# A change to a kernel

A Trainium2 kernel in raw Bass. Each change is traced through the code before it is run; then its result is given, and at the end why.

## The inputs

From the reference program:

~~~python
D_MODEL = 1024
BATCH = 1
SEQ = 256
DEPTH = 2
MEM_LEN = 256
HEAD_DIM = 64
N_SELF_HEADS = 12
N_KV_HEADS_SWA = 3
N_CROSS_HEADS = 4
SWA_WINDOW = 128
BLOCK = 128
ROPE_THETA = 10000.0
D_FF = 3584
N_EXPERTS = 8
TOP_K = 2
RMS_EPS = 1e-6
N_MIXERS = 2
MAX_START = 4096
SELF_W = N_SELF_HEADS * HEAD_DIM
KV_W_SWA = N_KV_HEADS_SWA * HEAD_DIM
CROSS_W = N_CROSS_HEADS * HEAD_DIM
IN_W_SWA = SELF_W + 2 * KV_W_SWA + CROSS_W
IN_W_SB = 3 * SELF_W + CROSS_W
MIX_W = SELF_W + CROSS_W
kernel_name = "hybrid_swa_stickbreak_memx_moe"
_drawn_inputs = setup_inputs
def setup_inputs(seed: int = 0) -> dict:
    key = jax.random.key(seed)
    ks = jax.random.split(key, 32)
    f32 = jnp.float32
    def nrm(k, shape, fan_in):
        return jax.random.normal(k, shape, f32) * (fan_in ** -0.5)
    def gain(k):
        return 1.0 + 0.05 * jax.random.normal(k, (D_MODEL,), f32)
    x = jax.random.normal(ks[0], (BATCH, SEQ, D_MODEL), f32)
    mem = jax.random.normal(ks[1], (BATCH, MEM_LEN, D_MODEL), f32)
    start = jax.random.randint(ks[2], (BATCH, 1), 0, MAX_START, dtype=jnp.int32)
    positions = start + jnp.arange(SEQ, dtype=jnp.int32)[None, :]
    return {
        "x": x,
        "mem": mem,
        "positions": positions,
        "l0_attn_pre_g": gain(ks[3]),
        "l0_mem_g": gain(ks[4]),
        "l0_w_in": nrm(ks[5], (D_MODEL, IN_W_SWA), D_MODEL),
        "l0_w_mem_kv": nrm(ks[6], (D_MODEL, 2 * CROSS_W), D_MODEL),
        "l0_sinks": 0.5 * jax.random.normal(ks[7], (N_SELF_HEADS,), f32),
        "l0_w_out": nrm(ks[8], (MIX_W, D_MODEL), MIX_W),
        "l0_attn_post_g": gain(ks[9]),
        "l0_ffn_pre_g": gain(ks[10]),
        "l0_w_gate": nrm(ks[11], (D_MODEL, D_FF), D_MODEL),
        "l0_w_up": nrm(ks[12], (D_MODEL, D_FF), D_MODEL),
        "l0_w_down": nrm(ks[13], (D_FF, D_MODEL), D_FF),
        "l0_ffn_post_g": gain(ks[14]),
        "l1_attn_pre_g": gain(ks[15]),
        "l1_mem_g": gain(ks[16]),
        "l1_w_in": nrm(ks[17], (D_MODEL, IN_W_SB), D_MODEL),
        "l1_w_mem_kv": nrm(ks[18], (D_MODEL, 2 * CROSS_W), D_MODEL),
        "l1_w_out": nrm(ks[19], (MIX_W, D_MODEL), MIX_W),
        "l1_attn_post_g": gain(ks[20]),
        "l1_ffn_pre_g": gain(ks[21]),
        "l1_w_router": nrm(ks[22], (D_MODEL, N_EXPERTS), D_MODEL),
        "l1_w_gate": nrm(ks[23], (N_EXPERTS, D_MODEL, D_FF), D_MODEL),
        "l1_w_up": nrm(ks[24], (N_EXPERTS, D_MODEL, D_FF), D_MODEL),
        "l1_w_down": nrm(ks[25], (N_EXPERTS, D_FF, D_MODEL), D_FF),
        "l1_ffn_post_g": gain(ks[26]),
    }
def setup_inputs(seed=0):
    import zlib
    import numpy as np
    out = dict(_drawn_inputs(seed))
    spreads = {}
    factors = {'l1_mem_g': 8.0}
    for name, (base, spread) in spreads.items():
        noise = np.random.default_rng([zlib.crc32(name.encode()), seed]).standard_normal(out[name].shape)
        drawn = base * np.exp(spread * noise) if base else spread * noise
        out[name] = __import__('jax').numpy.asarray(drawn.astype(out[name].dtype))
    for name, factor in factors.items():
        out[name] = (out[name] * factor).astype(out[name].dtype)
    return out
~~~

## The kernel

This version passes the check below. Parts that the changes do not touch are left out, as marked.

~~~python
from contextlib import ExitStack
import concourse.bass as bass
from concourse import mybir
P = 128
D = 1024
KD = D // P
S = 256
NT = S // P
HD = 64
NH = 12
NKV = 3
NC = 4
# ... lines 13 to 19 left out
CAP = 96
MAX_OVER = 2 * S // (CAP + 1)
MAX_JOBS = NE + MAX_OVER
NJ = MAX_JOBS + 1
# ... lines 24 to 53 left out
I32 = mybir.dt.int32
# ... lines 55 to 68 left out
G = 32
NGRP = CAP // G
QUAD = P // G
FB_E = (1536, 2048)
FF_E = (0, 1536)
# ... lines 74 to 78 left out
        self.at = {}
# ... lines 80 to 82 left out
        self.at[label] = (bank, n + 1)
        return self.drained[bank], n
    def full(self, label):
        bank, n = self.at[label]
        return self.filled[bank], n
    def empty(self, label):
        bank, n = self.at[label]
# ... lines 90 to 94 left out
def trunk(nc, t):
    with ExitStack() as ctx:
        def sb(name, shape, dt=F32):
            return ctx.enter_context(nc.sbuf_tensor(name, shape, dt))
        def sem(name):
            return ctx.enter_context(nc.semaphore(name))
        with ExitStack() as low:
# ... lines 102 to 104 left out
            x_hi = low.enter_context(nc.sbuf_tensor("x_hi", [P, KD, S], F32R))
            x_lo = low.enter_context(nc.sbuf_tensor("x_lo", [P, KD, S], F32R))
        with ExitStack() as low:
            whole = [low.enter_context(nc.sbuf_tensor(f"whole_{n}", [P, NT, D], F32R)) for n in ("hi", "lo")]
# ... lines 109 to 111 left out
        hres = sb("hres", [P, NT, D])
        memb = sb("memb", [P, NT, D])
        xn = sb("xn", [P, NT, D])
        reg_a = sb("reg_a", [P, 2 * D])
        reg_b = sb("reg_b", [P, 2 * D])
        mixT = sb("mixT", [P, KD, S])
        gains = sb("gains", [P, NG, D])
        with ExitStack() as low:
            work = low.enter_context(nc.sbuf_tensor("work", [P, 5632], F32))
        sb("work_below", [P, 5120])
        late = sb("late", [P, 512], F32R)
        ident = sb("ident", [P, P])
# ... lines 124 to 130 left out
        iota_i = work[:, 0:P].bitcast(I32)
        before = work[:, P:2 * P]
        band = work[:, 2 * P:4 * P]
# ... lines 134 to 137 left out
        pos_i = sb("pos_i", [P, NT], I32)
# ... lines 139 to 145 left out
        NU = 2 * (NKV + 1) * NT
        nmax = sb("nmax", [P, NU, 4])
# ... lines 148 to 150 left out
        wr = sb("wr", [P, KD, NE])
# ... lines 152 to 169 left out
        row_i = sb("row_i", [P, NT, 2], I32)
        last_f = sb("last_f", [P, 1])
        job_f = sb("job_f", [P, MAX_OVER + 2])
        job_i = sb("job_i", [P, MAX_OVER + 2], I32)
        entry = sb("entry", [P, NT, 2, 4], I32)
# ... lines 175 to 184 stand in the diff
        xT = reg_b[:, :].rearrange("p (k s) -> p k s", k=KD)
        probs = reg_a[:, :].rearrange("p (u b h k) -> p u b h k", u=2, b=2, h=2)
        probsT0 = reg_b[:, :].rearrange("p (u b h k q) -> p u b h k q", u=2, b=2, h=2, k=2)
# ... lines 188 to 193 left out
        qT = work[:, 0:1536].rearrange("p (c s) -> p c s", c=6)
        kT = work[:, 1536:3072].rearrange("p (c s) -> p c s", c=6)
        v = work[:, 3072:4608].rearrange("p (t c) -> p t c", t=NT)
        kmT = work[:, 4608:5120].rearrange("p (c s) -> p c s", c=2)
        vm = work[:, 5120:5632].rearrange("p (t c) -> p t c", t=NT)
        qcT = mixT[:, 6:8, :]
        kdup = mixT[:, 0:3, :].rearrange("p k s -> p (k s)").rearrange("p (t g u c) -> p t g u c", t=NT, g=NKV, u=2)
        act0 = work[:, 0:1024].rearrange("p (t c) -> p t c", t=2)
        hid0 = work[:, 1024:3072].rearrange("p (u t c) -> p u t c", u=2, t=NT)
        act_e = memb[:, :, :].rearrange("p t d -> p (t d)")
# ... lines 204 to 212 stand in the diff
        pick_at = work[:, 2048:2304].rearrange("p (t s) -> p t s", t=NT)
        pickT = late[:, 0:2 * P].rearrange("p (t s) -> p t s", t=NT)
        ident_r = late[:, 2 * P:3 * P]
        y_parts = [x[:, :, :].rearrange("p u c -> p (u c)") for x in (h_hi, h_lo)]
        zeros = xn[:, 0, :]
        y_sb = work[:, 4096:5120]
        part0, part1 = xn, memb
# ... lines 220 to 225 stand in the diff
            if layer == 0 and i < NKV:
                return u, layer, i, tt, qT, kT, (0, (tt + 1) * P), v, 0
            return u, layer, i, tt, qcT, kmT, (0, MEM), vm, 0
# ... lines 229 to 232 left out
        def bank(b, lo=0, hi=512):
            return psum[:, b, lo:hi]
# ... lines 235 to 248 left out
        act_chain, dve_chain, pool_chain = sem("act_chain"), sem("dve_chain"), sem("pool_chain")
# ... lines 250 to 261 left out
        moved, table_back, table_ok = sem("moved"), sem("table_back"), sem("table_ok")
        rows_in, index_ok = sem("rows_in"), sem("index_ok")
        zeros_ok, cleared, pick_last_ok = sem("zeros_ok"), sem("cleared"), sem("pick_last_ok")
# ... lines 265 to 268 left out
        eaten, x_full = sem("eaten"), sem("x_full")
        gate_out, up_out, turned_ok = sem("gate_out"), sem("up_out"), sem("turned_ok")
        y_out, y_low_ok, y_mid, y_rows = sem("y_out"), sem("y_low_ok"), sem("y_mid"), sem("y_rows")
        picked_ok, pickT_ok = sem("picked_ok"), sem("pickT_ok")
        bk = Banks(filled, drained)
        def cols(w, lo, hi):
            w = w.rearrange("(k p) n -> p k n", p=P)
            return [w[:, 4 * half:4 * half + 4, lo:hi] for half in range(2)]
# ... lines 277 to 290 left out
        for lo, hi in IN0:
            loads += cols(t["l0_w_in"], lo, hi)
        for lo in (0, 512):
            loads += cols(t["l0_w_out"], lo, lo + 512)
# ... lines 295 to 306 left out
        loads += [cols(t["l1_w_out"], lo, lo + 512)[half] for half in range(2) for lo in (0, 512)]
        PRE = len(loads)
        assert PRE % RAW == 0 and NPC % RAW == 0 and NPC % CUT == 0
        class Piece:
# ... lines 311 to 314 left out
            def source(self, e):
                lo, hi = FF_E[self.blk], FF_E[self.blk] + FB_E[self.blk]
                if self.kind == "d":
                    c = FB_E[self.blk] // P
# ... lines 319 to 325 stand in the diff
        ring_at = 0
        for kind, blk in (("g", 0), ("u", 0), ("g", 1), ("u", 1), ("d", 0), ("d", 1)):
            for i in range(FB_E[blk] // P // 2 if kind == "d" else KD):
                width = 2 * D if kind == "d" else FB_E[blk]
# ... lines 330 to 348 left out
        def cut0_parts(i):
            lo, hi = CUT0_COLS[i]
            return [x[:, CUT0_SLOT[i], lo:hi] for x in (w_hi, w_lo)]
        def cut0_raw(i):
            lo, hi = CUT0_COLS[i]
            return raw[:, (2 + i) % RAW, 0:hi - lo]
# ... lines 355 to 370 left out
        def _(pe):
            n_raw = [0]
            class Block:
# ... lines 374 to 381 left out
                def at(self, k, lo, hi):
                    return raw_at(self.n + k // 4, 4, self.w)[:, k % 4, lo:hi]
# ... lines 384 to 485 left out
            def scores(u, layer, i, tt, q, k, keys):
                lo, hi = keys
# ... lines 488 to 878 left out
            for tt in range(NT):
# ... lines 880 to 882 left out
                for k in range(KD):
                    ins = pe.matmul(bank(0, tt * NE, (tt + 1) * NE), xT[:, k, tt * P:(tt + 1) * P],
                                    wr[:, k, :], start=(k == 0), stop=(k == KD - 1))
# ... lines 886 to 898 left out
            pe.wait_ge(rows_ok, NT)
            pe.wait_ge(pick_ok, 1)
            for hf in range(2):
                begin(("pre-gather", hf), 4 + hf)
# ... lines 903 to 909 stand in the diff
            last_job = pe.value_load(job_i[0:1, MAX_OVER + 1:MAX_OVER + 2], min_val=NE - 1, max_val=MAX_JOBS - 1)
            for b in range(8):
                pe.wait_ge(drained[b], bk.count[b])
            def expert_job(j, last):
# ... lines 914 to 917 left out
                def expert_cols(kind, blk):
                    w = FB_E[blk] // QUAD
                    b0 = 0 if kind == "g" else NGRP
                    for k in range(KD):
# ... lines 922 to 928 stand in the diff
                def expert_down(blk):
                    pe.wait_ge(turned_ok, 2 * j + blk + 1)
                    h = turned_e[blk].rearrange("p (g c s) -> p g c s", g=NGRP, s=G)
                    n = FB_E[blk] // P // 2
                    for i in range(n):
                        x = landed("d", blk, i).rearrange("p (c n) -> p c n", c=2)
                        first, final = blk == 0 and i == 0, blk == 1 and i == n - 1
                        for c in range(2):
                            for q, (hf, g) in enumerate(((0, 0), (0, 1), (0, 2), (1, 0))):
                                pe.matmul(psum[G * q:G * q + G, 6, :], h[:, g, 2 * i + c, :],
                                          x[:, c, hf * 512:(hf + 1) * 512], start=(first and c == 0),
                                          stop=(final and c == 1), skip_group_check=True)
                        for q, (g, c) in enumerate(((1, 0), (2, 0), (1, 1), (2, 1))):
# ... lines 942 to 954 stand in the diff
                    for tt in range(NT):
                        ins = pe.transpose(bank(0, tt * P, (tt + 1) * P), pick_last[:, tt, :], ident[:, :])
                    ins.then_inc(x_full, 1)
                pe.wait_ge(picked_ok, j + 1)
                expert_cols("g", 0)
                expert_cols("u", 0)
                pe.wait_ge(gate_out, 2 * j + 1)
                expert_cols("g", 1)
                pe.wait_ge(up_out, 2 * j + 1)
                expert_cols("u", 1)
                pe.wait_ge(y_out, j + 1)
                pe.wait_ge(y_mid, j + 1)
# ... lines 967 to 974 stand in the diff
                pe.wait_ge(pickT_ok, 1)
                def others(tt, first):
                    pe.wait_ge(whole_lo, tt + 1)
# ... lines 978 to 985 left out
                def own(tt, first):
                    for hf in range(2):
                        b, cs = 2 + 2 * tt + hf, slice(hf * 512, (hf + 1) * 512)
                        pe.wait_ge(y_hi_ok, hf + 1)
                        pe.matmul(bank(b), pickT[0:CAP, tt, :], y_parts[0][0:CAP, cs],
                                  start=first, stop=False, skip_group_check=True)
                        pe.wait_ge(y_lo_ok, hf + 1)
                        ins = pe.matmul(bank(b), pickT[0:CAP, tt, :], y_parts[1][0:CAP, cs],
# ... lines 994 to 1006 left out
        def _(act):
            links = [0]
            def link(ins):
                links[0] += 1
                ins.then_inc(act_chain, 1)
                act.wait_ge(act_chain, links[0])
            def copy(label, out, src, scale=None):
                act.wait_ge(*bk.full(label))
                act.activation(out, src, ACT.Copy, scale=1.0 if scale is None else scale)\
                    .then_inc(bk.empty_sem(label), 1)
            def square_sum(norm, tt, out, src):
                act.activation(out, src, ACT.Square, accum_out=ssq[:, norm, tt:tt + 1]).then_inc(summed, 1)
            def drain_turned(tag, dst, tiles=range(NT)):
                for tt in tiles:
                    label = (tag, tt, 0)
                    copy(label, dst[:, 0:4, tt * P:(tt + 1) * P],
                         bank(bk.at[label][0]).rearrange("p (c s) -> p c s", c=4))
            def exps(u, i, layer, nk):
# ... lines 1025 to 1031 left out
                for b in range(2):
                    for s2 in range(2):
                        h = 2 * s2 + b
                        ins = act.activation(probs[:, u % 2, b, s2, 0:K], bank(2 * (u % 2) + b, s2 * K, (s2 + 1) * K),
                                             ACT.Exp, scale=SCALE, bias=nmax[:, u, h:h + 1],
                                             accum_out=psum_e[:, u, h:h + 1])
                    ins.then_inc(bk.empty_sem(("s", u, b)), 1)
            def turned_probs(u, nk):
                copy(("pT", u, 0), probsT(u)[:, 0, :, 0:nk, :],
                     bank(4).rearrange("p (h k q) -> p h k q", h=2, k=2)[:, :, 0:nk, :])
            def mixed(u, i, tt):
                copy(("o", u), mixT[:, 2 * i:2 * i + 2, tt * P:(tt + 1) * P],
# ... lines 1044 to 1063 left out
            def raise_part(label, out, src):
                act.wait_ge(*bk.full(label))
                act.activation(out, src, ACT.Copy).then_inc(part_hi, 1)
            def cut_high(m, n, round_no, free):
# ... lines 1068 to 1070 left out
                act.activation(w_hi[:, m % CUT, :], raw[:, n % RAW, :], ACT.Copy).then_inc(hi_ok, 1)
# ... lines 1072 to 1074 left out
            def cut_high_in(i):
# ... lines 1076 to 1079 left out
                act.activation(cut0_parts(i)[0], cut0_raw(i), ACT.Copy).then_inc(hi_ok, 1)
# ... lines 1081 to 1089 left out
            act.activation(ones_r, ones[0:1, :], ACT.Copy).then_inc(row_hi, 1)
            act.wait_ge(gain_row_in[PRE0], 16)
            act.activation(row_parts[0], gains[0:1, PRE0, :], ACT.Copy).then_inc(row_hi, 1)
# ... lines 1093 to 1163 left out
            def cut_high1st(i):
# ... lines 1165 to 1167 left out
                act.activation(cut1_parts(i)[0], raw[:, n % RAW, cut1_cols(i)], ACT.Copy).then_inc(hi_ok, 1)
# ... lines 1169 to 1181 left out
            def log_terms(*pairs):
                for p in pairs:
# ... lines 1184 to 1187 left out
                    ins = act.activation(soft[:, p % 2, :, :], psum[:, 2 * (p % 2):2 * (p % 2) + 2, 0:384], ACT.Abs)
# ... lines 1189 to 1206 left out
            copy(("qcT", 1), qcT, bank(4).rearrange("p (c s) -> p c s", c=2))
            copy(("v1b", 0), v[:, 0, 512:768], bank(6, 0, 256))
# ... lines 1209 to 1218 left out
            copy(("v1a", 0), v[:, 0, 0:512], bank(6))
# ... lines 1220 to 1245 left out
            def drain_rows(tt):
                for hf in range(2):
                    label = ("f1T", tt, hf)
                    copy(label, xT[:, 4 * hf:4 * hf + 4, tt * P:(tt + 1) * P],
# ... lines 1250 to 1256 left out
            for tt in range(NT):
                act.wait_ge(rstd_ok, NORM_COUNT[FPRE1, tt])
                act.activation(rows[:, tt, :], xn[:, tt, :], ACT.Copy, scale=rstd[:, FPRE1, tt:tt + 1])\
# ... lines 1260 to 1266 stand in the diff
            last_job = act.value_load(job_i[0:1, MAX_OVER + 1:MAX_OVER + 2], min_val=NE - 1, max_val=MAX_JOBS - 1)
            def others_high(tt):
                act.wait_ge(whole_in[tt], 16)
                act.activation(whole[0][:, tt, :], part0[:, tt, :], ACT.Copy).then_inc(whole_hi, 1)
            def expert_job(j, last):
                def gate(blk):
                    w = FB_E[blk] // QUAD
                    act.wait_ge(eaten, NJP * j + piece_at["g", blk, KD - 1] + 1)
                    if blk == 1:
                        act.wait_ge(up_out, 2 * j + 1)
                    act.activation(act_e[:, 0:NGRP * w].rearrange("p (g c) -> p g c", g=NGRP),
# ... lines 1278 to 1295 stand in the diff
                act.activation(y_low[G:2 * G, :], psum[2 * G:3 * G, 7, :], ACT.Copy)
                act.activation(y_low[2 * G:3 * G, :], psum[3 * G:4 * G, 7, :], ACT.Copy)
                act.activation(y_sb[0:G, 512:1024], psum[3 * G:4 * G, 6, :], ACT.Copy).then_inc(y_low_ok, 1)
                act.activation(y_sb[0:CAP, 0:512], psum[0:CAP, 6, :], ACT.Copy,
                               scale=gate_of[0:CAP, bass.ds(j, 1)]).then_inc(y_out, 1)
                if last:
                    act.wait_ge(y_out, j + 2)
                    for hf in range(2):
# ... lines 1304 to 1306 left out
                        act.activation(y_parts[0][0:CAP, cs], y_sb[0:CAP, cs], ACT.Copy).then_inc(y_hi_ok, 1)
# ... lines 1308 to 1312 left out
            for tt in range(NT):
                act.wait_ge(back_full, 2 * tt + 2)
                square_sum(FPOST1, tt, spare[:, tt, :],
                           psum[:, 2 + 2 * tt:4 + 2 * tt, :].rearrange("p a b -> p (a b)"))
        @block.vector
        def _(dve):
            links = [0]
            def link(ins):
                links[0] += 1
                ins.then_inc(dve_chain, 1)
                dve.wait_ge(dve_chain, links[0])
            def copy(label, out, src, scale=None):
                dve.wait_ge(*bk.full(label))
                ins = dve.tensor_copy(out, src) if scale is None else \
                    dve.tensor_scalar(out, src, scale, None, ALU.mult)
                ins.then_inc(bk.empty_sem(label), 1)
# ... lines 1329 to 1333 left out
            def scale_rows(norm, tt, out, src):
                gain_here(norm, tt)
                inverse_rms(norm, tt)
                ins = dve.scalar_tensor_tensor(out=out, in0=src, scalar=rstd[:, norm, tt:tt + 1],
                                               in1=gains[:, norm % NG, :], op0=ALU.mult, op1=ALU.mult)
                ins.then_inc(scaled, 1)
                dve.wait_ge(scaled, NORM_COUNT[norm, tt])
            def drain_turned(tag, dst, tiles=range(NT)):
                for tt in tiles:
                    label = (tag, tt, 1)
                    copy(label, dst[:, 4:8, tt * P:(tt + 1) * P],
                         bank(bk.at[label][0]).rearrange("p (c s) -> p c s", c=4))
            def add_normed(norm, tt, out, src):
                dve.tensor_tensor(out[:, tt, :], src, gains[:, norm % NG, :], ALU.mult).then_inc(scaled, 1)
                dve.wait_ge(scaled, NORM_COUNT[norm, tt])
                inverse_rms(norm, tt)
                dve.scalar_tensor_tensor(out=hres[:, tt, :], in0=out[:, tt, :], scalar=rstd[:, norm, tt:tt + 1],
                                         in1=hres[:, tt, :], op0=ALU.mult, op1=ALU.add).then_inc(added, 1)
            def post_norm(norm, tt, labels, out):
# ... lines 1353 to 1355 left out
                add_normed(norm, tt, out, psum[:, at:at + 2, :].rearrange("p a b -> p (a b)"))
# ... lines 1357 to 1360 left out
            def row_max(u, layer, i, tt, nk):
# ... lines 1362 to 1364 left out
                src = psum[:, 2 * (u % 2):2 * (u % 2) + 2, 0:2 * K].rearrange("p b (h k) -> p b h k", h=2)
                link(dve.tensor_reduce(nmax[:, u, :].rearrange("p (h b) -> p b h", b=2), src, AX.X, ALU.max))
                if layer == 0 and i < NKV:
                    link(dve.scalar_tensor_tensor(out=nmax[:, u, :], in0=nmax[:, u, :], scalar=-SCALE,
                                                  in1=nsinks[:, 4 * i:4 * i + 4], op0=ALU.mult, op1=ALU.min))
                    dve.tensor_tensor(esink[:, u, :], nmax[:, u, :], sinks[:, 4 * i:4 * i + 4], ALU.add)\
                        .then_inc(max_ok, 1)
                else:
                    dve.tensor_scalar(nmax[:, u, :], nmax[:, u, :], -SCALE, None, ALU.mult).then_inc(max_ok, 1)
# ... lines 1374 to 1415 left out
            def cut_rest_in(i):
                dve.wait_ge(hi_ok, i + 1)
                hi, lo = cut0_parts(i)
                dve.tensor_tensor(lo, cut0_raw(i), hi.bitcast(F32), ALU.subtract).then_inc(lo_ok, 1)
            def scale_first(norm, src):
# ... lines 1421 to 1423 left out
                for tt in range(NT):
                    inverse_rms(norm, tt)
                    dve.scalar_tensor_tensor(out=xn[:, tt, :], in0=src[:, tt, :], scalar=rstd[:, norm, tt:tt + 1],
                                             in1=psum[:, b:b + 2, :].rearrange("p a b -> p (a b)"), op0=ALU.mult,
                                             op1=ALU.mult).then_inc(scaled, 1)
# ... lines 1429 to 1510 left out
            for i, (kind, b, half) in enumerate(pieces):
# ... lines 1512 to 1517 left out
                if kind == "u":
# ... lines 1519 to 1521 left out
                    dve.tensor_tensor(hid0[:, b % 2, tt, :].rearrange("p (c q) -> p q c", c=CB),
                                      act0[:, tt, :].rearrange("p (q c) -> p q c", c=CB),
                                      bank(bk.at[label][0]).rearrange("p (q c) -> p q c", c=CB),
                                      ALU.mult).then_inc(bk.empty_sem(label), 1)
# ... lines 1526 to 1528 left out
            def cut_rest1st(i):
                n = cut1_load(i)
                dve.wait_ge(hi_ok, BASE1 + i + 1)
                hi, lo = cut1_parts(i)
                dve.tensor_tensor(lo, raw[:, n % RAW, cut1_cols(i)], hi.bitcast(F32), ALU.subtract).then_inc(lo_ok, 1)
# ... lines 1534 to 1568 left out
            def stick_low(p):
                hi, lo = mix1(p, slice(0, S))
# ... lines 1571 to 1614 left out
            def gain_rows(norm, tt, n_added):
                gain_here(norm, tt)
                dve.wait_ge(added, n_added + tt + 1)
                dve.tensor_tensor(xn[:, tt, :], hres[:, tt, :], gains[:, norm % NG, :], ALU.mult).then_inc(scaled, 1)
# ... lines 1619 to 1631 left out
            link(dve.tensor_tensor(mask2[:, :, :, :],
                                   iota_s[:, 0:NE].unsqueeze(1).unsqueeze(1).to_broadcast((P, NT, 2, NE)),
                                   top_i[:, :, 0:2].unsqueeze(3).to_broadcast((P, NT, 2, NE)), ALU.is_equal))
            dve.tensor_tensor(chosen_b[:, :, :], mask2[:, :, 0, :], mask2[:, :, 1, :], ALU.add)\
                .then_inc(chosen_ok, 1)
            link(dve.tensor_tensor(chosen[:, :, :], mask2[:, :, 0, :], mask2[:, :, 1, :], ALU.add))
# ... lines 1638 to 1640 left out
            dve.tensor_tensor(gate2[:, :, 0:1], gate2[:, :, 0:1], rstd[:, FPRE1, :].unsqueeze(2), ALU.mult)\
# ... lines 1642 to 1644 left out
            dve.scalar_tensor_tensor(out=rank[:, :, :], in0=bank(5, 0, NT * NE).rearrange("p (t e) -> p t e", t=NT),
                                     scalar=1.0, in1=chosen[:, :, :], op0=ALU.add, op1=ALU.mult)\
# ... lines 1647 to 1652 left out
            link(dve.tensor_scalar(slot_of[:, :, :], rank[:, :, :], -1.0, None, ALU.add))
            link(dve.tensor_scalar(over[:, 1, :], over[:, 0, :], float(CAP), None, ALU.is_gt))
            link(dve.scalar_tensor_tensor(out=over[:, 3, :], in0=over[:, 0, :], scalar=float(2 * CAP),
                                          in1=over[:, 1, :], op0=ALU.is_gt, op1=ALU.add))
            link(dve.tensor_tensor_scan(over[:, 2, :], ones[:, 0:NE], over[:, 3, :], 0.0, ALU.mult, ALU.add))
            for c in range(2):
                dve.tensor_scalar(job_f[:, MAX_OVER + c:MAX_OVER + c + 1], over[:, 2, NE - 1:NE], float(NE - c), None,
                                  ALU.add)
            link(dve.tensor_tensor(over_sel[:, :, :], over[:, 2, :].unsqueeze(1).to_broadcast((P, MAX_OVER, NE)),
# ... lines 1662 to 1668 stand in the diff
            link(dve.reciprocal(gate2[:, :, 2:3], gate2[:, :, 2:3]))
            link(dve.tensor_tensor(gate2[:, :, 3:4], gate2[:, :, 1:2], gate2[:, :, 2:3], ALU.mult))
            dve.tensor_copy(entry[:, :, :, 2:3].bitcast(F32), gate2[:, :, 2:4].unsqueeze(3))
            dve.wait_ge(slots_ok, 1)
            for tt in range(NT):
                for c in range(2):
                    ins = dve.scalar_tensor_tensor(out=junk8[:, 0:NE], in0=slot_of[:, tt, :], scalar=1.0,
                                                   in1=mask2[:, tt, c, :], op0=ALU.mult, op1=ALU.mult,
# ... lines 1677 to 1685 left out
            def expert_job(j, last):
                def hidden(blk):
                    w = FB_E[blk] // QUAD
                    x = hid_e[:, 0:NGRP * w]
                    if blk == 1:
                        dve.wait_ge(turned_ok, 2 * j + 1)
                    dve.wait_ge(gate_out, 2 * j + blk + 1)
                    dve.wait_ge(eaten, NJP * j + piece_at["u", blk, KD - 1] + 1)
                    dve.tensor_tensor(x.rearrange("p (g c r) -> p g c r", g=NGRP, r=G),
                                      act_e[:, 0:NGRP * w].rearrange("p (g r c) -> p g c r", g=NGRP, r=G),
                                      psum[:, NGRP:2 * NGRP, 0:w].rearrange("p g (r c) -> p g c r", r=G),
                                      ALU.mult).then_inc(up_out, 1)
                    dve.wait_ge(up_out, 2 * j + blk + 1)
# ... lines 1699 to 1704 stand in the diff
                dve.wait_ge(table_ok, 1)
                dve.wait_ge(y_low_ok, j + 1)
                for g in (1, 2):
                    ins = dve.tensor_tensor(y_sb[G * g:G * g + G, 512:1024], psum[G * (g - 1):G * g, 7, :],
                                            y_low[G * g:G * g + G, :], ALU.add)
                ins.then_inc(y_mid, 1)
                dve.wait_ge(y_mid, j + 2)
                dve.tensor_scalar(y_sb[0:CAP, 512:1024], y_sb[0:CAP, 512:1024], gate_of[0:CAP, bass.ds(j, 1)], None,
                                  ALU.mult).then_inc(y_rows, 1)
                if last:
                    for hf in range(2):
                        cs = slice(hf * 512, (hf + 1) * 512)
                        dve.wait_ge(y_hi_ok, hf + 1)
                        dve.tensor_tensor(y_parts[1][0:CAP, cs], y_sb[0:CAP, cs], y_parts[0][0:CAP, cs].bitcast(F32),
# ... lines 1719 to 1725 left out
            for tt in range(NT):
                dve.wait_ge(summed, NORM_COUNT[FPOST1, tt])
                dve.tensor_tensor(part1[:, tt, :], psum[:, 2 + 2 * tt:4 + 2 * tt, :].rearrange("p a b -> p (a b)"),
                                  gains[:, FPOST1 % NG, :], ALU.mult).then_inc(scaled, 1)
                dve.wait_ge(scaled, NORM_COUNT[FPOST1, tt])
                inverse_rms(FPOST1, tt)
                for lo, hi in STORES[tt]:
                    dve.scalar_tensor_tensor(out=hres[:, tt, lo:hi], in0=part1[:, tt, lo:hi],
                                             scalar=rstd[:, FPOST1, tt:tt + 1], in1=hres[:, tt, lo:hi],
                                             op0=ALU.mult, op1=ALU.add).then_inc(added, 1)
        @block.gpsimd
        def _(pool):
            links = [0]
            def link(ins):
                links[0] += 1
                ins.then_inc(pool_chain, 1)
                pool.wait_ge(pool_chain, links[0])
            def load_gain(n):
                g = t[NORMS[n]].rearrange("(a d) -> a d", a=1).to_broadcast((P, D))
                pool.dma_start(gains[:, n % NG, :], g).then_inc(gain_in[n % NG], 16)
            def where(m, lo, cmp, fill, step, ch):
                x = m[:, lo:lo + P]
                return pool.affine_select(out=x, in_=x, compare_op=cmp, fill=fill, base=0, pattern=[[step, P]],
                                          channel_multiplier=ch)
            def inverse_rms(norm, tt):
                x = rstd[:, norm, tt:tt + 1]
                pool.wait_ge(summed, NORM_COUNT[norm, tt])
                link(pool.tensor_scalar(x, ssq[:, norm, tt:tt + 1], 1.0 / D, EPS, ALU.mult, ALU.add))
# ... lines 1754 to 1756 left out
            link(pool.memset(ident[:, :], 0.0))
            where(ident, 0, ALU.not_equal, 1.0, -1, 1).then_inc(ident_ok, 1)
# ... lines 1759 to 1769 left out
            link(pool.iota(goal_of[:, :], pattern=[[0, NJ]], base=SLOTS, channel_multiplier=1))
            link(pool.tensor_copy(blank[:, :, 1:2], goal_of[:, :].unsqueeze(2)))
            link(pool.iota(row_i[:, :, :], pattern=[[P, NT], [0, 2]], base=0, channel_multiplier=1))
            link(pool.tensor_copy(entry[:, :, :, 0:1], row_i[:, :, :].unsqueeze(3)))
            link(pool.iota(row_i[:, :, :], pattern=[[P, NT], [S, 2]], base=0, channel_multiplier=1))
            link(pool.tensor_copy(entry[:, :, :, 1:2], row_i[:, :, :].unsqueeze(3)))
            pool.dma_start(table.rearrange("(j p) f -> p j f", p=P), blank[:, :, :]).then_inc(blank_ok, 16)
# ... lines 1777 to 1784 left out
            pool.tensor_copy(ident_b[:, :], ident[:, :])
# ... lines 1786 to 1788 left out
            def expert_rows():
                pool.wait_ge(tables_ok, 1)
                pool.tensor_scalar(expert_at[:, :], iota_s[:, 0:NE], float(P), None, ALU.mult)
                link(pool.tensor_tensor(moved_by[:, :], over[:, 2, :], over[:, 3, :], ALU.subtract))
                for tt in range(NT):
                    pool.tensor_scalar(second[:, tt, :], slot_of[:, tt, :], float(CAP), None, ALU.is_ge)
                    pool.tensor_scalar(third[:, tt, :], slot_of[:, tt, :], float(2 * CAP), float(P - CAP),
                                       ALU.is_ge, ALU.mult)
                link(pool.tensor_scalar(moved_by[:, :], moved_by[:, :], float(P), float(NE * P - CAP),
                                        ALU.mult, ALU.add))
                link(pool.tensor_tensor(moved_by[:, :], moved_by[:, :], expert_at[:, :], ALU.subtract))
                for tt in range(NT):
                    pool.tensor_tensor(second[:, tt, :], second[:, tt, :], moved_by[:, :], ALU.mult)
                    ins = pool.tensor_tensor(slot_of[:, tt, :], slot_of[:, tt, :], expert_at[:, :], ALU.add)
                link(ins)
                link(pool.tensor_tensor(second[:, :, :], second[:, :, :], third[:, :, :], ALU.add))
                pool.tensor_tensor(slot_of[:, :, :], slot_of[:, :, :], second[:, :, :], ALU.add).then_inc(slots_ok, 1)
                pool.wait_ge(blank_ok, 16)
                pool.wait_ge(entries_ok, 1)
                for tt in range(NT):
                    for c in range(2):
                        pool.indirect_dma_start(
                            out=table, out_offset=bass.IndirectOffsetOnAxis(ap=row_i[:, tt, c:c + 1], axis=0),
                            in_=entry[:, tt, c, :], in_offset=None).then_inc(moved, 16)
                link(pool.tensor_scalar(last_f[:, :], job_f[:, MAX_OVER:MAX_OVER + 1], -1.0, -float(P), ALU.add, ALU.mult))
                link(pool.tensor_scalar(row_f[:, :, :], row_f[:, :, :], last_f[:, 0:1], None, ALU.add))
                for tt in range(NT):
                    pool.tensor_scalar(pick_last[:, tt, :], iota_s[:, :], row_f[:, tt, 0:1], None, ALU.is_equal)
                    ins = pool.tensor_scalar(pick_at[:, tt, :], iota_s[:, :], row_f[:, tt, 1:2], None, ALU.is_equal)
                link(ins)
# ... lines 1819 to 1827 stand in the diff
                pool.wait_ge(rows_out, 16 * NT)
                pool.wait_ge(tables_ok, 1)
                n_jobs = pool.value_load(job_i[0:1, MAX_OVER:MAX_OVER + 1], min_val=NE, max_val=MAX_JOBS)
# ... lines 1831 to 1842 stand in the diff
                    pool.wait_ge(y_out, j + 2)
                    pool.wait_ge(y_rows, j + 1)
                    pool.tensor_tensor(idle[:, 1:2], mhalf[:, :], mhalf[:, :], ALU.add)
                    pool.indirect_dma_start(
                        out=ys, out_offset=bass.IndirectOffsetOnAxis(ap=give_i[0:CAP, 0:1], axis=0),
                        in_=y_sb[0:CAP, :], in_offset=None).then_inc(moved, 16)
                for tt in range(NT):
                    pool.wait_ge(parts_in[tt], 16)
                    pool.dma_start(part0[:, tt, :], ys[S + tt * P:S + (tt + 1) * P, :], accum_op=ALU.add)\
                        .then_inc(whole_in[tt], 16)
            for norm, tt in NORM_ORDER:
# ... lines 1854 to 1864 left out
                if (norm, tt) == (FPRE1, NT - 1):
                    for u in range(NT):
                        pool.wait_ge(rows_ok, u + 1)
                        pool.dma_start(xs[u * P:(u + 1) * P, :], rows[:, u, :]).then_inc(rows_out, 16)
# ... lines 1869 to 1871 left out
        def _(sp):
# ... lines 1873 to 1930 left out
            for tt in range(NT):
                for lo, hi in STORES[tt]:
                    n_stored += 1
                    sp.wait_ge(added, 6 + n_stored)
                    sp.dma_start(t["out"][0, tt * P:(tt + 1) * P, lo:hi], hres[:, tt, lo:hi]).then_inc(stored, 16)
# ... lines 1936 to 1954 left out
~~~

## The check

Each version is built for the chip and then run in the instruction-level simulator with its race detector on. The run must end, and the outputs must be finite and agree with the reference within bounds. A version can fail by a data race, a semaphore race, a deadlock, NaN or inf, wrong values, a read of memory that it has not written, or a refusal by the build. The simulator fills memory that was never written with NaN and refuses most reads of bytes that still belong to an earlier tile.

## Change 1, to the kernel above

~~~diff
--- before.py
+++ after.py
@@ -175,10 +175,8 @@
         blank = sb("blank", [P, NJ, 4], I32)
         table_in = blank
         goal_of = sb("goal_of", [P, NJ], I32)
-        token_of = nmax[:, 0:4, :].rearrange("p a b -> p (a b)")[:, 0:NJ].bitcast(I32)
         gate_of = recip[:, 0:4, :].rearrange("p a b -> p (a b)")[:, 0:NJ]
         idle = sb("idle", [P, 2])
-        take_i = sb("take_i", [P, 1], I32)
         give_i = sb("give_i", [P, 1], I32)
         psum = ctx.enter_context(nc.psum_tensor("psum", [P, 8, 512], F32))
         memT = reg_a[:, :].rearrange("p (k s) -> p k s", k=KD)
@@ -204,9 +202,14 @@
         hid_e = work[:, 0:1536]
         y_low = work[:, 1536:2048]
         turned_e = [reg_a[:, 0:NGRP * FB_E[0] // QUAD], reg_b[:, 0:NGRP * FB_E[1] // QUAD]]
-        picked = reg_a[:, 1152:1152 + KD * CAP].rearrange("p (k s) -> p k s", k=KD)
+        picked_flat = reg_a[:, 1152:1152 + KD * CAP]
+        picked = picked_flat.rearrange("p (g k s) -> p g k s", g=NGRP, k=KD)
+        table_q = work[:, 2304:2304 + NJ * QUAD * 4].bitcast(I32).rearrange("p (n f) -> p n f", f=4)
+        token_f = work[:, 2048:2048 + NJ * QUAD]
+        token_q = work[:, 2112:2112 + NGRP].bitcast(I32)
+        quad = work[:, 2120:2121]
         pick = work[:, 2560:2816].rearrange("p (t s) -> p t s", t=NT)
-        x_rows = work[:, 3072:4096]
+        x_rows = work[:, 3072:3072 + NGRP * D // QUAD]
         row_parts = [x[0:1, :, :].rearrange("p u c -> p (u c)") for x in (h_hi, h_lo)]
         ones_r = x_lo[0:1, 0, 0:P]
         pick_last = work[:, 2816:3072].rearrange("p (t s) -> p t s", t=NT)
@@ -220,6 +223,7 @@
         rows = mixT[:, :, :].rearrange("p (t a) s -> p t (a s)", t=NT)
         spare = reg_a[:, :].rearrange("p (t d) -> p t d", t=NT)
         xs = nc.dram_tensor("xs", (S, D), F32, kind="Internal").ap()
+        xs_q = xs.rearrange("s (j m) -> (s j) m", j=QUAD)
         ys = nc.dram_tensor("ys", (SLOTS + P, D), F32, kind="Internal").ap()
         table = nc.dram_tensor("table", (NJ * P, 4), I32, kind="Internal").ap()
         def unit(u, layer, i, tt):
@@ -319,7 +323,7 @@
                     rows_of = t["l1_w_down"][bass.ds(e, 1), lo:hi, :].rearrange("e (p c) n -> p (e c) n", c=c)
                     return rows_of[:, 2 * self.i:2 * self.i + 2, :]
                 w = t["l1_w_gate" if self.kind == "g" else "l1_w_up"]
-                return w[bass.ds(e, 1), self.i * P:(self.i + 1) * P, lo:hi].rearrange("e p n -> p e n")
+                return w[bass.ds(e, 1), :, lo:hi].rearrange("e (p c) n -> p (e c) n", c=KD)[:, self.i:self.i + 1, :]
             def dest(self):
                 return self.tile.rearrange("p (c n) -> p c n", c=2 if self.kind == "d" else 1)
         job_pieces = []
@@ -903,7 +907,8 @@
                 for c in range(4):
                     k = 4 * hf + c
                     for tt in range(NT):
-                        ins = pe.matmul(bank(4 + hf, c * CAP, (c + 1) * CAP), rows[:, tt, k * P:(k + 1) * P],
+                        x = rows[:, tt, :].rearrange("p (m c) -> p c m", c=KD)[:, k, :]
+                        ins = pe.matmul(bank(4 + hf, c * CAP, (c + 1) * CAP), x,
                                         pick[:, tt, 0:CAP], start=(tt == 0), stop=(tt == NT - 1))
                 end(ins, ("pre-gather", hf))
             pe.wait_ge(tables_ok, 1)
@@ -922,7 +927,7 @@
                         x = landed(kind, blk, k)
                         for g in range(NGRP):
                             for c in range(QUAD):
-                                ins = pe.matmul(psum[G * c:G * c + G, b0 + g, 0:w], picked[:, k, G * g:G * g + G],
+                                ins = pe.matmul(psum[G * c:G * c + G, b0 + g, 0:w], picked[:, g, k, :],
                                                 x[:, w * c:w * c + w], start=(k == 0), stop=(k == KD - 1),
                                                 skip_group_check=True)
                         ins.then_inc(eaten, 1)
@@ -942,13 +947,6 @@
                             ins = pe.matmul(psum[G * q:G * q + G, 7, :], h[:, g, 2 * i + c, :], x[:, c, 512:1024],
                                             start=first, stop=final, skip_group_check=True)
                         ins.then_inc(eaten, 1)
-                def next_rows():
-                    pe.wait_ge(rows_in, 16 * j + 16)
-                    pe.wait_ge(gate_out, 2 * j + 2)
-                    for k in range(KD):
-                        ins = pe.transpose(bank(k // 4, k % 4 * CAP, (k % 4 + 1) * CAP),
-                                           x_rows[0:CAP, k * P:(k + 1) * P], ident[0:CAP, 0:CAP])
-                    ins.then_inc(x_full, 1)
                 def turn_last():
                     pe.wait_ge(pick_last_ok, 1)
                     pe.wait_ge(gate_out, 2 * j + 2)
@@ -967,8 +965,6 @@
                 expert_down(0)
                 if last:
                     turn_last()
-                else:
-                    next_rows()
                 expert_down(1)
                 if not last:
                     return
@@ -1260,7 +1256,8 @@
                     .then_inc(rows_ok, 1)
             act.wait_ge(gap_ok, 1)
             act.activation(gate2[:, :, 1:2], gate2[:, :, 0:1], ACT.Exp).then_inc(gexp_ok, 1)
-            copy(("pre-gather", 0), picked[:, 0:4, :], bank(4, 0, 4 * CAP).rearrange("p (k s) -> p k s", k=4))
+            copy(("pre-gather", 0), picked.rearrange("p g k s -> p k g s")[:, 0:4],
+                 bank(4, 0, 4 * CAP).rearrange("p (k g s) -> p k g s", k=4, g=NGRP))
             act.sem_inc(picked_ok, 1)
             act.sem_inc(y_out, 1)
             act.wait_ge(tables_ok, 1)
@@ -1278,18 +1275,14 @@
                                    psum[:, 0:NGRP, 0:w], ACT.Silu).then_inc(gate_out, 1)
                 gate(0)
                 gate(1)
-                act.wait_ge(x_full, j + 1)
                 if last:
+                    act.wait_ge(x_full, 1)
                     act.activation(ident_r, ident[:, :], ACT.Copy)
                     act.activation(pickT, bank(0, 0, 2 * P).rearrange("p (t s) -> p t s", t=NT), ACT.Copy)\
                         .then_inc(pickT_ok, 1)
                     act.wait_ge(eaten, NJP * j + piece_at["d", 1, 0])
                     others_high(0)
                     others_high(1)
-                else:
-                    act.activation(picked.rearrange("p (b k) s -> p b k s", b=2),
-                                   psum[:, 0:2, 0:4 * CAP].rearrange("p b (k s) -> p b k s", k=4), ACT.Copy)\
-                        .then_inc(picked_ok, 1)
                 act.wait_ge(table_ok, 1)
                 act.wait_ge(moved, 16 * j + TABLED)
                 act.wait_ge(eaten, NJP * j + NJP)
@@ -1662,7 +1655,8 @@
                                    iota_s[:, 0:MAX_OVER].unsqueeze(2).to_broadcast((P, MAX_OVER, NE)), ALU.is_le))
             link(dve.tensor_reduce(job_f[:, 0:MAX_OVER], over_sel[:, :, :], AX.X, ALU.add))
             dve.tensor_copy(job_i[:, :], job_f[:, :]).then_inc(tables_ok, 1)
-            copy(("pre-gather", 1), picked[:, 4:8, :], bank(5, 0, 4 * CAP).rearrange("p (k s) -> p k s", k=4))
+            copy(("pre-gather", 1), picked.rearrange("p g k s -> p k g s")[:, 4:8],
+                 bank(5, 0, 4 * CAP).rearrange("p (k g s) -> p k g s", k=4, g=NGRP))
             dve.sem_inc(y_mid, 1)
             dve.wait_ge(gexp_ok, 1)
             link(dve.tensor_scalar(gate2[:, :, 2:3], gate2[:, :, 1:2], 1.0, None, ALU.add))
@@ -1699,6 +1693,10 @@
                     dve.transpose(turned_e[blk], x).then_inc(turned_ok, 1)
                 hidden(0)
                 hidden(1)
+                if not last:
+                    dve.wait_ge(rows_in, 16 * NGRP * j + 16 * NGRP)
+                    dve.transpose(picked, x_rows.rearrange("p (g r c) -> p g c r", g=NGRP, c=KD))\
+                        .then_inc(picked_ok, 1)
                 if last:
                     for tt in range(NT):
                         others_low(tt)
@@ -1819,9 +1817,18 @@
                 pool.tensor_tensor(pick_last[:, :, :], pick_last[:, :, :], pick_at[:, :, :], ALU.add)\
                     .then_inc(pick_last_ok, 1)
                 pool.wait_ge(moved, TABLED)
+                for q in range(QUAD):
+                    pool.dma_start(table_q[G * q:G * q + G],
+                                   table.rearrange("(n r) f -> r n f", r=G))\
+                        .then_inc(table_back, 16)
                 pool.dma_start(table_in[:, :, :], table.rearrange("(j p) f -> p j f", p=P)).then_inc(table_back, 16)
-                pool.wait_ge(table_back, 16)
-                pool.tensor_copy(token_of[:, :].unsqueeze(2), table_in[:, :, 0:1])
+                pool.wait_ge(pick_last_ok, 1)
+                for q in range(QUAD):
+                    link(pool.memset(quad[G * q:G * q + G, :], float(q)))
+                pool.wait_ge(table_back, 16 * (QUAD + 1))
+                link(pool.tensor_copy(token_f.unsqueeze(2), table_q[:, :, 0:1]))
+                link(pool.tensor_scalar(token_f, token_f, float(QUAD), None, ALU.mult))
+                link(pool.tensor_scalar(token_f, token_f, quad, None, ALU.add))
                 pool.tensor_copy(goal_of[:, :].unsqueeze(2), table_in[:, :, 1:2])
                 link(pool.tensor_copy(gate_of[:, :].unsqueeze(2), table_in[:, :, 2:3].bitcast(F32)))
                 pool.sem_inc(table_ok, 1)
@@ -1831,12 +1838,14 @@
                 pool.wait_ge(cleared, 16 * (SLOTS // P))
                 with pool.Fori(0, n_jobs - 1) as j:
                     pool.wait_ge(picked_ok, j + 1)
-                    pool.tensor_copy(take_i[:, :], token_of[:, bass.ds(j + 1, 1)]).then_inc(index_ok, 1)
+                    pool.tensor_copy(token_q, token_f[:, bass.ds(QUAD * j + QUAD, NGRP)]).then_inc(index_ok, 1)
                     pool.wait_ge(index_ok, 2 * j + 1)
                     pool.tensor_tensor(idle[:, 0:1], mhalf[:, :], mhalf[:, :], ALU.add)
-                    pool.indirect_dma_start(
-                        out=x_rows[0:CAP, :], out_offset=None, in_=xs,
-                        in_offset=bass.IndirectOffsetOnAxis(ap=take_i[0:CAP, 0:1], axis=0)).then_inc(rows_in, 16)
+                    for g in range(NGRP):
+                        pool.indirect_dma_start(
+                            out=x_rows[:, g * D // QUAD:(g + 1) * D // QUAD], out_offset=None, in_=xs_q,
+                            in_offset=bass.IndirectOffsetOnAxis(ap=token_q[:, g:g + 1], axis=0))\
+                            .then_inc(rows_in, 16)
                     pool.wait_ge(moved, 16 * j + TABLED)
                     pool.tensor_copy(give_i[:, :], goal_of[:, bass.ds(j, 1)]).then_inc(index_ok, 1)
                     pool.wait_ge(index_ok, 2 * j + 2)
~~~

### Trace

1. Hunks in order.
- `token_of`, `take_i` removed.
- `picked` becomes `(g k s)` in `reg_a[:, 1152:1920]`; new views of `work`: `table_q`, `token_f`, `token_q`, `quad`; `x_rows` shrinks to 768 columns.
- `xs_q`: `xs` as 1024 rows of 256.
- Gate/up piece `i` loads weight rows `8p + i`.
- Pre-gather matmul takes a stride-8 view of `rows`.
- `expert_cols` reads `picked[:, g, k, :]`.
- PE `next_rows` and its call removed (`rows_in`, `gate_out`, `x_full`, banks 0-1).
- ACT pre-gather copy uses a rearranged `picked`.
- ACT waits `x_full >= 1` only when `last`; its `picked` copy and `picked_ok` increment removed.
- DVE pre-gather copy rearranged.
- DVE transposes `x_rows` into `picked`, waits `rows_in`, increments `picked_ok`.
- Pool: four DMAs into `table_q`, `quad` memsets, `token_f` arithmetic, `table_back >= 80`.
- Pool loop: `token_q`, three gathers per job on `rows_in`.

2. Sizes. `MAX_OVER = 512 // 97 = 5`, NE = 8, `MAX_JOBS = 13`, `NJ = 14`, `NGRP = 3`, `QUAD = 4`. Columns of `work`: `token_f` 2048:2104, `token_q` 2112:2115, `quad` 2120, `table_q` 2304:2528, `pick` from 2560, `x_rows` 3072:3840. The new views are disjoint from each other. Three lie inside `pick_at` (2048:2304). `table` has 1792 rows, so `n` = 56, matching `table_q`'s 56 entries. Last trip of the loop, j = 11: `ds(48, 3)` stays below 56.

3. Is `pick_at` still being read when its bytes are rewritten? Its last reader is the add that increments `pick_last_ok`. `pool.wait_ge(pick_last_ok, 1)` precedes the memsets and the `token_f` copy. The `table_q` DMAs are issued before that wait but land at 2304 and up, outside `pick_at`. Earlier users of 2304:2528 (`kT`, `hid0`) belong to attention, which routing depends on by data; `moved >= TABLED` comes after routing. No overlap remains open.

4. Pool chain. Each memset is `link`ed and starts at partition 0, 32, 64 or 96. `table_back >= 80` counts all five DMAs, so only the full sum meets it. Other waiters on `table_back` are not printed; ACT and DVE wait on `table_ok`. The copy and both `tensor_scalar` ops are `link`ed, so `token_f` is complete before the loop. `quad` is a `[128,1]` fp32 pointer scalar. `blank[:, :, 0]`, the token of an empty slot, is written in omitted lines; the old gather read the same field for slots below 96.

5. Index values. On partition 32q + r, `table_q[.., n]` is table row 32n + r. For n = 4(j+1) + g that is slot 32g + r of job j+1. The index 4·token + q selects `xs[token, 256q:256q+256]`, with a maximum of 1023. So `x_rows[32q+r, 256g+m] = xs[tok, 256q+m]`.

6. Transpose values. The view `(g r c) -> g c r` reads m = 8r' + c. The Trainium skill, "VectorE: DVE Perf Modes", states that the DVE transposes independent 32×32 blocks. Then `picked[32q+r', g, c, s] = xs[tok(32g+s), 8(32q+r') + c]`, that is feature d = 8p + k. The weights' `(p c)` split with c = 8 gives row 8p + i on partition p. The pre-gather operand `rows[.., 8m + k]` puts d = 8m + k on output partition m, and bank column `c*96 + 32g + s` maps to `picked[:, g, k, s]`. The three layouts agree. The output is a contiguous 4-D view; the input has three free dims with an inner step of 8. The passing transpose uses 2-D operands, so acceptance of these views is not shown by the printed lines.

7. Does the DVE overwrite `picked` while the PE reads it? The PE's last read in job j is `expert_cols("u", 1)`. `hidden(1)` waits `eaten >= NJP*j + piece_at["u",1,7] + 1`, and the transpose follows it in DVE order. Matmuls complete in order, and the increment rides the last one. For job 0 the two pre-gather copies precede those reads. `turned_e[0]` ends at column 1152, where `picked` begins. The write is ordered.

8. `picked_ok`. ACT gives 1; the DVE gives j + 2 after job j. PE and Pool wait j + 1. The Pool's wait therefore follows the transpose that read `x_rows` for job j−1, which closes the rewrite of `x_rows`. No cycle: the Pool's gathers of trip j need `picked_ok >= j+1` and the Pool's earlier waits, none of which needs the DVE's transpose of job j.

9. `rows_in`. Thresholds are 48, 96, and so on. Gathers of trip j+1 are issued only after `picked_ok >= j+2`, which follows the DVE's wait at 48(j+1). Each threshold is the full count of all DMAs issued so far.

10. `token_q` rewrite. Trip j+1's copy follows `picked_ok >= j+2`, hence completion of the gathers that read it. `index_ok >= 2j+1` orders the copy before the gathers. The counts on `index_ok` are unchanged.

11. Waits lost with `next_rows` and the ACT copy.
- PE `gate_out >= 2j+2` before `expert_down(1)`: that call waits `turned_ok >= 2j+2`, which follows the DVE's `gate_out >= 2j+2`. Covered.
- PE job j+1 `expert_cols("g", 0)` writes banks 0-2, last read by ACT `gate(1)` of job j. `picked_ok >= j+2` comes from the DVE after `hidden(1)` waited `gate_out >= 2j+2`. Covered.
- Banks 3-5, read by the DVE in `hidden(1)`: it waits its own `up_out` before the transposes. Covered.
- ACT `gate(0)` of job j+1 rewrites `act_e`, read by `hidden(1)` of job j: `eaten` of job j+1 follows `picked_ok >= j+2`, which follows that read.
- `x_full` is now incremented only in `turn_last`, so 1 matches. Other users are not printed.

12. DVE neighbours. The preceding transpose reads `hid_e` and writes `reg_b`; the new one reads `work[3072:3840]` and writes `reg_a[1152:]`. These are disjoint. The following ops touch `y_sb` (4096:5120), `y_low` and bank 7. The new instruction has one SBUF input. All 128 partitions and 768 columns of `x_rows` are written by the three gathers before it reads them.

13. Job 0's `picked_ok` comes from ACT's `sem_inc`, which covers no DVE copy by itself; the PE's `drained[b] >= bk.count[b]` loop over all eight banks orders both pre-gather copies before the first job. `x_rows` at 3072 is clear of `pick` and `pick_last`.

14. Descriptor load. Each `table_q` DMA moves 32 × 56 runs of 16 bytes, 1792 in all, the same count as the `table_in` DMA. All five are issued back to back from the Pool queue. The Trainium skill, "Debugging Trainium Hangs", warns that too many descriptors for the SBUF carveout can hang that queue, and gives no count. This stays a possibility, not a finding.

15. Weighing. No race, count mismatch or layout mismatch was found. The riskiest new access is the DVE transpose into `picked`, closed by `hidden(1)`'s `eaten` wait and `dve.wait_ge(rows_in, 16 * NGRP * j + 16 * NGRP)`. Remaining risks are a build refusal of the 4-D transpose views or of the five table DMAs. The forecast is a pass.

Verdict before the run: it passes the check (chance of passing: 62 in 100).

### Result

The version passed the check. It also gave the right result on a Trainium2 chip.

## Why change 1 passed

A near version failed with a data race:

~~~text
RaceCondition: Serialization hazard (Pool instruction with Q7 core 0 writing SBUF partitions 32-47 then Pool instruction with Q7 core 2 writing SBUF partitions 32-47): the earlier instruction is Pool instruction #146 and engine Pool is only synchronized with Pool instructions through #139 when the current instruction issues; two Q7 cores both reading, or both writing, the same 16 SBUF partitions at the same time can corrupt data and hang the Pool engine (seen on trn2 hardware). Make the Pool engine wait for the earlier instruction's completion before it issues the current one.
Earlier instruction:
[cut]
~~~

From that version to this one:

~~~diff
--- before.py
+++ after.py
@@ -1825,5 +1825,5 @@
                 pool.wait_ge(pick_last_ok, 1)
                 for q in range(QUAD):
-                    pool.memset(quad[G * q:G * q + G, :], float(q))
+                    link(pool.memset(quad[G * q:G * q + G, :], float(q)))
                 pool.wait_ge(table_back, 16 * (QUAD + 1))
                 link(pool.tensor_copy(token_f.unsqueeze(2), table_q[:, :, 0:1]))
~~~

The fragile place was the new `quad` fill on the Pool engine, four memsets that start at partitions 0, 32, 64 and 96. The line that keeps it right is `link(pool.memset(quad[G * q:G * q + G, :], float(q)))`: `link` makes the engine wait on `pool_chain` for each instruction's completion before the next issues.

The near version lacked `link` and failed. In a Pool compute instruction the Q7 cores are counted from the operand's start partition, so the memset for q = 1 writes partitions 32-47 with core 0. The message names core 0, then core 2, both writing 32-47. The earlier instruction, #146, is that memset: it is the only one of the four unlinked memsets that writes partitions 32-47. The later is `pool.tensor_copy(token_f.unsqueeze(2), table_q[:, :, 0:1])`, the next Pool compute write to reach those partitions. It starts at partition 0, so core 2 writes 32-47. Between them stood only the remaining memsets and `pool.wait_ge(table_back, 16 * (QUAD + 1))`, which counts DMAs.

The rule comes from the message: two Q7 cores both writing the same 16 partitions at once can corrupt data and hang the engine. It goes by partitions, so the disjoint columns of `quad` (2120) and `token_f` (2048:2104) do not help. The Trainium skill, "GPSIMD Engine Reference", states that consecutive Pool instructions are no barrier between the cores.

The trace in hindsight. Step 3 is false in one detail: it says `kT` and `hid0` both belong to attention, but `hid0` holds the hidden values of the layer 0 feed-forward block, the product of `act0` and the up projection. Routing depends on that block by data too, so the step's conclusion stands. Step 4 recorded the deciding fact, "Each memset is `link`ed and starts at partition 0, 32, 64 or 96", but did not name the hazard of two Q7 cores on the same partitions that the `link` closes. Step 15 ranked the DVE transpose into `picked` as the riskiest access; the near run failed at the memsets instead. The pass and the chip run settle the doubts of step 6 (4-D transpose views) and step 14 (five table DMAs on the Pool queue) for these inputs. Steps 3, 4 and 11 rested on left-out lines: earlier users of columns 2304:2528, the token of an empty slot, other users of `table_back` and `x_full`.

To carry over. When a change adds Pool compute writes that start at a partition other than 0, check that the Pool engine waits for their completion before a later Pool write that reaches the same 16 partitions from a different start partition, even in other columns. A wait on the semaphore of DMAs that were issued before those writes, like `table_back` here, does not give that order.
